# A change to a kernel

A Trainium2 kernel in raw Bass. Each change is traced through the code before it is run; then its result is given, and at the end why.

## The inputs

From the reference program:

~~~python
D_MODEL = 1024
BATCH = 1
SEQ = 512
DEPTH = 1
HEAD_DIM = 64
BRANCH_W = D_MODEL // 4
N_BRANCH = 4
N_HEADS = BRANCH_W // HEAD_DIM
SC_K = 3
SB_BLOCK = 128
SSM_GROUPS = 2
SSM_STATE = 64
SSM_CONV_K = 4
SSM_CHUNK = 256
SSM_CONV_DIM = BRANCH_W + 2 * SSM_GROUPS * SSM_STATE
MOBA_BLOCK = 256
MOBA_TOPK = 3
MOBA_QCHUNK = 128
SEQ_MULTIPLE = 256
FFN_HIDDEN = ((8 * D_MODEL + 3 * 256 - 1) // (3 * 256)) * 256
RMS_EPS = 1e-6
W_A_IN = 3 * BRANCH_W
W_B_IN = 3 * BRANCH_W
W_C_IN = BRANCH_W + SSM_CONV_DIM + N_HEADS
W_D_IN = 3 * BRANCH_W
W_G_IN = N_BRANCH * D_MODEL
IN_SPLITS = [W_A_IN, W_A_IN + W_B_IN, W_A_IN + W_B_IN + W_C_IN,
             W_A_IN + W_B_IN + W_C_IN + W_D_IN]
N_IN = W_A_IN + W_B_IN + W_C_IN + W_D_IN + W_G_IN
CHUNK = 64
EPS = 1e-6
ATT_HEADS = 16
ATT_KV_HEADS = 2
ATT_GROUP = ATT_HEADS // ATT_KV_HEADS
ATT_WIDTH = ATT_HEADS * HEAD_DIM
KV_WIDTH = ATT_KV_HEADS * HEAD_DIM
WINDOW = 128
WINDOW_CHUNKS = WINDOW // CHUNK
ROPE_THETA = 500000.0
def setup_inputs(seed=0):
    out = dict(first_inputs(seed))
    for name, value in second_inputs(seed + 1).items():
        if name != "x":
            out[name + "_2"] = value
    return out
def setup_inputs(seed=0):
    import zlib
    import numpy as np
    out = dict(_drawn_inputs(seed))
    spreads = {}
    factors = {'ssm_conv_b': 4.486,
     'ssm_norm_g': 6.155,
     'norm2_g': 4.616,
     'final_g': 2.75,
     'norm_g_2': 3.039,
     'b_merge_2': 24.563,
     'att_sinks_2': 64.0,
     'sg_b_2': 2.889,
     'sg_ln_g_2': 8.0,
     'sg_ln_b_2': 28.96}
    for name, (base, spread) in spreads.items():
        noise = np.random.default_rng([zlib.crc32(name.encode()), seed]).standard_normal(out[name].shape)
        drawn = base * np.exp(spread * noise) if base else spread * noise
        out[name] = __import__('jax').numpy.asarray(drawn.astype(out[name].dtype))
    for name, factor in factors.items():
        out[name] = (out[name] * factor).astype(out[name].dtype)
    return out
~~~

## The kernel

This version passes the check below. Parts that the changes do not touch are left out, as marked.

~~~python
import numpy as np
import concourse.bass as bass
from concourse import mybir
from contextlib import ExitStack
SEQ, DM = 512, 1024
P = 128
KD = DM // P
TT = SEQ // P
HEADS, DH = 4, 64
BW = HEADS * DH
FFN = 2816
FT = FFN // P
FFN_PARTS = (8, 8, 6)
EPS = 1e-6
NEG = -1e30
UC = 256
# ... lines 17 to 35 left out
RBANK = [(0, 0), (1, 0), (2, 0), (1, 384)]
QREG = [(1152, 128), (896, 256), (512, 384), (0, 512)]
# ... lines 38 to 44 stand in the diff
    AX = mybir.AxisListType
    EXP_LN, EXP_TANH = "natural_log_exp_and_others", "exp_and_others"
    ctx = ExitStack()
    with ctx:
        base = (nc.sbuf_base + 31) // 32 * 32
        def place(name, shape, kb, dt=f32):
            return nc.alloc_sbuf_tensor_at(name, shape, dt, offset=base + int(kb * KB))
        sems = {}
        def sem(name):
            if name not in sems:
                sems[name] = ctx.enter_context(nc.semaphore(name))
            return sems[name]
# ... lines 57 to 67 left out
        sml = place("sml", [P, 256], 113)
        R = place("R", [P, SEQ], 114)
        Z0 = 116.0
# ... lines 71 to 126 left out
        cs2 = place("cs2", [P, 2, SEQ], 48)
# ... lines 128 to 131 left out
        sgh = place("sgh", [P, KD, SEQ], Z0, f32r)
        sgl = place("sgl", [P, KD, SEQ], Z0 + 16, f32r)
# ... lines 134 to 139 stand in the diff
        za = place("za", [P, 4, SEQ], Z0 + 56)
        za_last = place("za_last", [P, 2, SEQ], Z0 + 28)
        k2 = place("k2", [P, 2, SEQ], Z0 + 64)
        v2 = place("v2", [P, TT, GW], Z0 + 68)
        wp = place("wp", [P, 3, 2, 256], Z0 + 70)
# ... lines 145 to 148 left out
        zb = place("zb", [P, 2, SEQ], Z0 + 68)
        sgt = place("sgt", [P, 2, SEQ], Z0 + 72)
# ... lines 151 to 157 stand in the diff
        g4t = place("g4t", [P, 2, SEQ], D0 + 1.5)
# ... lines 159 to 172 left out
        def pcol(name, i, n=1):
            return prm[:, PAR[name][0] + i:PAR[name][0] + i + n]
        ss = sml[:, 0:4]
        rcol = sml[:, 4:8]
# ... lines 177 to 187 left out
        mls = sml[:, 140:144]
        mrl = sml[:, 144:148]
        wmx = sml[:, 148:154]
        wnm = sml[:, 154:160]
        wls = sml[:, 160:166]
        wes = sml[:, 166:172]
        bns = sml[:, 172:220]
# ... lines 195 to 204 stand in the diff
            return ap.bitcast(f32)
        def outer(row):
            return row.rearrange("p (c q) -> p c q", q=P)[:, 0::3, :]
        def halves(bank, row):
            return (outer(row), outer(bank[0:64, :])), (row[:, P:3 * P], bank[64:P, P:3 * P])
        def head_rows(h):
            return slice(64 * (h % 2), 64 * (h % 2) + 64)
# ... lines 212 to 214 left out
        def cols(w, c0, n, k0=0, k=KD):
# ... lines 216 to 227 left out
        n_e0 = _n
        n_qz = n_e0 + 1
        n_vs = n_qz + 8
        n_ga = n_vs + 4
        n_uz = n_ga + 8
        n_gs = n_uz + 8
        n_o2 = n_gs + 8
# ... lines 235 to 240 stand in the diff
            return 16 * sum(dmas(m) for m in range(n % 2, n + 1, 2))
        block = ctx.enter_context(nc.Block())
        @block.sync
        def _(sp):
            sp.dma_start(ident, cst1[:, 0:P]).then_inc(sem("start_in"), 16)
            sp.dma_start(prm[:, :], par).then_inc(sem("start_in"), 16)
# ... lines 247 to 249 left out
            def load(n, src, dst=None):
                sp.dma_start(raw[:, n % 2] if dst is None else dst, src).then_inc(sem(f"raw_in{n % 2}"), 16)
            def slot_free(n):
                if n >= 2:
                    sp.wait_ge(sem("lo_done"), 2 * (n - 1))
            a_cols = (IN_XA, IN_BG, IN_CG, IN_X, IN_BC, IN_Z, IN_QD, IN_KD, IN_VD, IN_QB, IN_KB, IN_VB)
            for n, c in enumerate(a_cols):
                slot_free(n)
                load(n, cols(w_in, c, UC))
                if n == 0:
                    for q in range(4):
                        load_x(q)
                    sp.dma_start(c1[:, P:], cst1[:, P:]).then_inc(sem("c1_in"), 16)
                if n == 1:
                    sp.dma_start(wdt_in[:, :, :], cols(w_in, IN_DT, HEADS)).then_inc(sem("wdt_in"), 16)
            def stream(n0, count, sources):
                with sp.Fori(0, count // 2) as i:
                    for j in range(2):
# ... lines 268 to 271 left out
                        sp.wait_ge(sem("lo_done"), 2 * u + 2 * (n0 - 1))
                        for src, dst in parts:
                            sp.dma_start(dst, src).then_inc(sem(f"raw_in{slot}"), 16)
# ... lines 275 to 278 left out
            for q, br in enumerate(ORDER):
                stream(n_b0 + 4 * q, 4, both(tiles_of(w_in, IN_G + br * DM), tiles_of(w_branch[br], 0, 0, 2, raw_b)))
            stream(n_c0, 4, both(tiles_of(w_o, 0)))
            sp.wait_ge(sem("tile_done"), tiles_before(n_c0))
            sp.dma_start(cs2[:, :, :], cst2a.rearrange("p (a s) -> p a s", a=2)).then_inc(sem("c2_in"), 16)
# ... lines 284 to 290 stand in the diff
                                                  for c, at in ((0, 0), (FFN, P))])
                half = part // 2
                stream(n0 + part, 4, both(tiles_of(w_down, 0, h0, half), tiles_of(w_down, 0, h0 + half, part - half, raw, half)))
            slot_free(n_e0)
            for k in (0, 4):
                load(n_e0, cols(w_in2, I2_K, UC, k, 4), raw[:, n_e0 % 2, k:k + 4])
            sp.wait_ge(sem("tile_done"), tiles_before(n_e0))
            sp.dma_start(sgw[:, :, :], sg_w.rearrange("g i j -> i g j")).then_inc(sem("sgw_in"), 16)
            def stream_pairs(n0, first, second):
                with sp.Fori(0, 4) as p:
                    for j, (w, c0) in enumerate((first, second)):
# ... lines 302 to 304 left out
                        sp.wait_ge(sem("lo_done"), 4 * p + 2 * (n0 + j - 1))
                        sp.dma_start(raw[:, slot], src).then_inc(sem(f"raw_in{slot}"), 16)
# ... lines 307 to 312 left out
            for t in range(TT):
                if t == 1:
                    sp.wait_ge(sem("out_act"), 1)
                else:
                    sp.wait_ge(sem("out_dve"), max(t, 1))
                sp.dma_start(out[t * P:(t + 1) * P, :], ot[:, t, :]).then_inc(sem("o_out"), 16)
            sp.wait_ge(sem("o_out"), 64)
# ... lines 320 to 352 left out
        for st, at in enumerate((24, 33)):
            MIX.setdefault(at, []).append(("swap", st))
# ... lines 355 to 357 left out
        @block.tensor
# ... lines 359 to 368 stand in the diff
                    pe.wait_ge(sem("hi_done"), n + 1)
                half = (3 * kts // 2 + 1) // 2
                for k in range(kts):
# ... lines 372 to 377 left out
                    mm(bank[:, :], w, xh[:, k, :], start=(k == 0), stop=False)
                    mm(bank[:, :], w, xl[:, k, :], start=False, stop=False)
                    if hook and k == half - 1:
# ... lines 381 to 383 left out
                for k in range(kts):
# ... lines 385 to 392 stand in the diff
                    t = i if per_bank == TT else (T % 2) * per_bank + i
                    o = bank[:, i * w_cols:(i + 1) * w_cols]
                    for k in range(KD):
                        w, tok = slice(c0, c0 + w_cols), slice(t * P, (t + 1) * P)
                        mm(o, hh[:, k, tok], whi[:, s, k, w], start=(k == 0), stop=False)
                        mm(o, hl[:, k, tok], whi[:, s, k, w], start=False, stop=False)
                        last = mm(o, hh[:, k, tok], wlo[:, s, k, w], start=False, stop=(k == KD - 1))
# ... lines 400 to 476 left out
            def st_mn(g):
# ... lines 478 to 480 left out
                mm(M[1][:, :], ones, msq[:, g, :], start=True, stop=True).then_inc(sem("ysum_ps"), 1)
            def st_mo1(h):
                if h == 0:
                    pe.wait_ge(sem("tile_free"), tiles_before(9))
# ... lines 485 to 520 left out
                    pe.wait_ge(sem("tile_free"), tiles_before(12))
# ... lines 522 to 584 left out
            for f, (n0, part, h0) in enumerate(ffn_units):
                if f == 0:
                    gemm_fm(tiles_before(n0), n0, n0 % 2, hh, hl, KD, 0, True, ready=("h2_lo", 0))
                    pe.wait_ge(sem("acc0"), KD)
                    mm(M[0][:, :], ones, acc0[:, :], start=True, stop=True).then_inc(sem("norm_ps"), 1)
# ... lines 590 to 603 left out
            mm(M[1][:, :], ones, acc2[:, :], start=True, stop=True).then_inc(sem("norm_ps"), 1)
# ... lines 605 to 614 left out
            def turn_keys():
                pe.wait_ge(sem("rcol_read"), 1)
                pe.wait_ge(sem("tile_free"), tiles_before(n_e0) + 2)
# ... lines 618 to 623 left out
            def w_scores(s):
                m, c = s // TT, s % TT
                if s % 8 == 0:
# ... lines 627 to 641 stand in the diff
                pe.wait_ge(sem("w_p"), s + 1)
                if s >= 1:
                    pe.wait_ge(sem("w_pt"), s)
                for h in range(2):
                    for kb_ in keys_of(c):
                        last = nc.tensor.transpose(M[2][:, (2 * h + kb_) * P:(2 * h + kb_ + 1) * P],
                                                   wp[:, s % 3, h, kb_ * P:(kb_ + 1) * P], ident)
                last.then_inc(sem("w_t"), 1)
            def w_values(s):
                m, c = s // TT, s % TT
                pe.wait_ge(sem("w_pt"), s + 1)
                if c == 0 and m >= 1:
                    pe.wait_ge(sem("w_o"), m)
                kv = m // 4
# ... lines 656 to 729 left out
        def _(act):
# ... lines 731 to 743 left out
            def link(ins):
                links[0] += 1
                ins.then_inc(sem("act_link"), 1)
                act.wait_ge(sem("act_link"), links[0])
# ... lines 748 to 755 left out
            for m in range(KD):
                act.wait_ge(sem("xT_ps"), m + 1)
                fn(hh[:, m, :], (G + M)[m][:, :], ACT.Copy, scale=pcol("g1", m)).then_inc(sem("h_hi"), 1)
# ... lines 759 to 762 left out
            for t in range(TT):
                if t >= 1:
                    act.wait_ge(sem("ss"), t)
                fn(sqjunk[:, :], xtm[:, t, :], ACT.Square, accum_out=ss[:, t:t + 1]).then_inc(sem("ss"), 1)
            act.wait_ge(sem("ss"), TT)
            rsqrt(rcol, ss, DM).then_inc(sem("rcol"), 1)
            fn(ealog, pcol("alog", 0, 4), ACT.Exp).then_inc(sem("ealog"), 1)
# ... lines 770 to 773 left out
            def st_dtT():
                act.wait_ge(sem("dt_abs"), 1)
                fn(dta, dta, ACT.Exp, scale=-1.0).then_inc(sem("dt_exp"), 1)
# ... lines 777 to 783 left out
            def st_mh1(h):
                act.wait_ge(sem("seg"), h + 1)
                fn(dec[:, :], dec[:, :], ACT.Exp).then_inc(sem("decay"), 1)
# ... lines 787 to 818 left out
            def st_st1(h):
# ... lines 820 to 827 left out
                fn(stl[:, :], stl[:, :], ACT.Exp, scale=-1.0).then_inc(sem("st_exp"), 1)
                act.wait_ge(sem("st_exp"), h + 1)
                fn(stl[:, :], stl[:, :], ACT.Ln, bias=1.0).then_inc(sem("st_ln"), 1)
# ... lines 831 to 835 left out
            def st_st2(h):
                act.wait_ge(sem("st_arg"), h + 1)
                fn(stl[:, :], stl[:, :], ACT.Exp).then_inc(sem("st_we"), 1)
            def st_st3(h):
                out_hi(M[3], "st_o", yh[0], "yb_hi", h)
            def st_swap(st):
                if st == 0:
                    act.wait_ge(sem("yc_lo"), 2)
                    act.wait_ge(sem("tile_free"), tiles_before(8))
                else:
                    act.wait_ge(sem("mo_s"), HEADS)
                    act.wait_ge(sem("tile_free"), tiles_before(11))
                for half, whole in ((qs, (qd, qb)[st]), (ks, (kd, kb)[st])):
                    for to in (0, 64):
                        act.dma_start(half[to:to + 64, :, :], whole[64 - to:P - to, :, :]).then_inc(sem("swapped"), 16)
# ... lines 851 to 867 left out
                            act.wait_ge(sem("tile_free"), tiles_before(5) + i - 3)
# ... lines 869 to 879 left out
            for i in range(N_B):
                n = n_b0 + i
                for j in range(2):
# ... lines 883 to 885 left out
                    act.wait_ge(sem("tile_free"), tiles_before(n) + 2 * j + 1)
                    sigmoid(gt[:, t % 2, :], gt[:, t % 2, :], 0.5).then_inc(sem("gate"), 1)
                    if i // 4 == 3:
                        m = t - 24
                        act.wait_ge(sem("m_sum"), m + 1)
                        fn(mh[:, m, :], merged[:, m, :], ACT.Copy, scale=0.5).then_inc(sem("m_hi"), 1)
                    run_mix(stages, 24 + t)
            for p in range(4):
                for j in range(2):
# ... lines 895 to 897 left out
                    act.wait_ge(sem("tile_free"), tiles_before(n_c0) + m + 1)
# ... lines 899 to 901 left out
                    fn(hh[:, m, :], xT[:, m, :], ACT.Copy, scale=pcol("g2", m)).then_inc(sem("h2_hi"), 1)
            act.preload_act_table_set(EXP_LN)
            act.wait_ge(sem("norm_ps"), 1)
            rsqrt(R[:, :], M[0][:, :], DM).then_inc(sem("R2"), 1)
            for f, (n0, part, h0) in enumerate(ffn_units):
# ... lines 907 to 910 left out
                        act.wait_ge(sem("tile_free"), 4 * i + tiles_before(n) + 1)
# ... lines 912 to 917 left out
                for m in range(KD):
# ... lines 919 to 921 left out
                    act.wait_ge(sem("tile_free"), tiles_before(n) + m % 2 + 1)
# ... lines 923 to 925 left out
                    fn(sq2[:, m % 2, :], xT[:, m, :], ACT.Square, scale=pcol("fg", m)).then_inc(sem("sq12"), 1)
                    fn(hh[:, m, :], xT[:, m, :], ACT.Copy, scale=fgng[:, m:m + 1]).then_inc(sem("h3_hi"), 1)
# ... lines 928 to 931 left out
            fn(r2[:, :], r1[:, :], ACT.Exp, scale=-1.0).then_inc(sem("r1_sq"), 1)
            act.wait_ge(sem("r1_sq"), 1)
            fn(r1[:, :], r1[:, :], ACT.Exp, scale=-0.5).then_inc(sem("r1"), 1)
            act.wait_ge(sem("n3_var"), 1)
            rsqrt(r2[:, :], r2[:, :], DM).then_inc(sem("r2"), 1)
            act.preload_act_table_set(EXP_TANH)
# ... lines 938 to 949 stand in the diff
                    act.wait_ge(sem("w_v"), s - 1)
# ... lines 951 to 956 left out
            def w_out(s):
                if s % TT == TT - 1:
                    m = s // TT
                    act.wait_ge(sem("w_o"), m + 1)
                    fn(ath[:, m, :], att_t[:, :], ACT.Copy).then_inc(sem("at_hi"), 1)
            def w_slot(limit):
# ... lines 963 to 967 left out
                if 0 <= i - 3 < STEPS:
                    w_turned(i - 3)
                if i < STEPS:
                    w_exp(i)
                pos[0] += 1
            def swap_halves(tiles, T):
# ... lines 974 to 981 stand in the diff
                    act.wait_ge(sem("za"), m - 1)
                sigmoid(za_e[:, m % 2, :], za_tile(m)).then_inc(sem("za_e"), 1)
            swap_halves(1, tiles_before(n_e0) + 1)
            for p in range(4):
                n = n_qz + 2 * p
# ... lines 987 to 996 stand in the diff
                            attention_gate(2 * p)
# ... lines 998 to 1008 left out
            for t in range(TT):
                act.wait_ge(sem("tile_free"), tiles_before(n_vs + 4))
                fn(vg[:, t, :], vg[:, t, :], ACT.Gelu).then_inc(sem("vs_act"), 1)
            act.wait_ge(sem("ln_var"), 1)
            fn(lrs, lrs, ACT.Sqrt).then_inc(sem("ln_rs"), 1)
            def gates(n0, buf, i0, bias0):
                for p in range(4):
                    for u in range(2):
                        if n0 != n_ga or p + u > 0:
                            split(n0 + 2 * p + u + 1)
                        if u == 0:
                            for j in range(2):
                                m = 2 * p + j
                                act.wait_ge(sem("tile_free"), tiles_before(n0 + 2 * p) + j + 1)
                                fn(buf[:, j, :], buf[:, j, :], ACT.Sigmoid, bias=pcol("bm", bias0 + m)).then_inc(sem("gm_act"), 1)
# ... lines 1024 to 1033 left out
                    act.wait_ge(sem("tile_free"), tiles_before(n) + j + 1)
# ... lines 1035 to 1037 left out
                    act.wait_ge(sem("tile_free"), tiles_before(n + 1) + j + 1)
# ... lines 1039 to 1053 left out
                    act.wait_ge(sem("tile_free"), tiles_before(n_o2) + m + 1)
# ... lines 1055 to 1061 left out
            rsqrt(rcol, M[0][:, 0:TT], DM).then_inc(sem("R4"), 1)
            act.wait_ge(sem("R4"), 1)
            act.wait_ge(sem("o_copied"), KD)
            fn(ot[:, 1, :], ot[:, 1, :], ACT.Copy, scale=rcol[:, 1:2]).then_inc(sem("out_act"), 1)
        @block.vector
        def _(dve):
            v = nc.vector
            tt, ts, stt = v.tensor_tensor, v.tensor_scalar, v.scalar_tensor_tensor
            links = [0]
            def link(ins):
                links[0] += 1
                ins.then_inc(sem("dve_link"), 1)
                dve.wait_ge(sem("dve_link"), links[0])
            def tile_ready(T):
                dve.wait_ge(sem("tile_done"), T + 1)
# ... lines 1077 to 1085 stand in the diff
                tile_ready(T)
                for i, (t, dst) in enumerate(dsts):
                    last = ts(dst, G[T % 4][:, i * w:(i + 1) * w], rcol[:, t:t + 1], None, ALU.mult)
                last.then_inc(sem("tile_free"), 1)
            dve.wait_ge(sem("start_in"), 32)
            for m in range(KD):
# ... lines 1092 to 1094 left out
                for g in {0: (0,), KD - 1: (1, 2, 3)}.get(m, ()):
                    v.tensor_copy(xT[:, g, :], G[g][:, :]).then_inc(sem("xg_kept"), 1)
            ts(half_c, pcol("cw", 0, 20), 0.5, None, ALU.mult)
            tt(fgng, pcol("fg", 0, 8), pcol("ng2", 0, 8), ALU.mult)
            dve.wait_ge(sem("rcol"), 1)
# ... lines 1100 to 1118 left out
            def silu_out(i, dst, val):
                dve.wait_ge(sem("sig"), i + 1)
                stt(out=dst, in0=etmp[:, :], scalar=1.0, in1=val, op0=ALU.add, op1=ALU.mult).then_inc(sem("silu"), 1)
# ... lines 1122 to 1130 left out
            def st_dt():
                dve.wait_ge(sem("dt_ps"), 1)
                tt(dtf[:, :], M[0][:, :], R[:, :], ALU.mult).then_inc(sem("dt_f"), 1)
            def st_dtT():
# ... lines 1135 to 1154 left out
                stt(out=adt.rearrange("p (t h) -> p t h", h=HEADS), in0=dtv.rearrange("p (t h) -> p t h", h=HEADS), scalar=-1.0,
                    in1=ealog.unsqueeze(1).broadcast_to((P, TT, HEADS)), op0=ALU.mult, op1=ALU.mult).then_inc(sem("adt"), 1)
            def spread(h):
# ... lines 1158 to 1161 left out
                wide = a.broadcast_to((P, TT, P))
                link(v.tensor_copy(adtb[:, :, :], wide))
                tt(adtb_l[:, :, :], wide, as_f32(adtb[:, :, :]), ALU.subtract).then_inc(sem("adtb"), 1)
# ... lines 1165 to 1214 left out
            def st_mo1(h):
# ... lines 1216 to 1227 left out
                ts(mnm, mmx, -1.0, None, ALU.mult).then_inc(sem("mo_nm"), 1)
# ... lines 1229 to 1303 left out
            for i in range(N_B):
                n, br = n_b0 + i, i // 4
                for j in range(2):
# ... lines 1307 to 1309 left out
                    tt(g, G[T % 4][:, :], R[:, :], ALU.mult).then_inc(sem("tile_free"), 1)
# ... lines 1311 to 1314 left out
                            .then_inc(sem("tile_free"), 1)
                    else:
                        stt(out=g, in0=g, scalar=1.0, in1=G[(T + 1) % 4][:, :], op0=ALU.add, op1=ALU.mult)\
                            .then_inc(sem("tile_free"), 1)
                        dve.wait_ge(sem("tile_free"), T + 2)
# ... lines 1320 to 1329 left out
            def accumulate(acc, sq, m, name):
                if m == 0:
                    v.tensor_copy(acc[:, :], sq[:, 0, :]).then_inc(sem(name), 1)
                else:
                    dve.wait_ge(sem(name), m)
                    tt(acc[:, :], acc[:, :], sq[:, m % 2, :], ALU.add).then_inc(sem(name), 1)
            def add_residual(T, m):
                tile_ready(T)
                tt(xT[:, m, :], xT[:, m, :], G[T % 4][:, :], ALU.add).then_inc(sem("tile_free"), 1)
# ... lines 1339 to 1346 left out
            def hidden_pair(i, n0, h0, before):
                for j in range(2):
# ... lines 1349 to 1352 left out
                    tt(fg_t[:, s, :], G[T % 4][:, :], R[:, :], ALU.mult).then_inc(sem("tile_free"), 1)
                    dve.wait_ge(sem("tile_done"), 4 * i + T + 2)
                    tt(fu_t[:, s, :], G[(T + 1) % 4][:, :], R[:, :], ALU.mult).then_inc(sem("tile_free"), 1)
                    dve.wait_ge(sem("tile_free"), 4 * i + T + 2)
                    dve.wait_ge(sem("gate_act"), 2 * i + h0 + j + 1)
                    tt(fu_t[:, s, :], fu_t[:, s, :], fg_t[:, s, :], ALU.mult).then_inc(sem("dve_link"), 1)
                    dve.wait_ge(sem("dve_link"), 4 * i + before + 2 * j + 1)
                    ts(flat(ah), fu_t[:, s, :], 1.0, None, ALU.mult).then_inc(sem("dve_link"), 1)
                    dve.wait_ge(sem("dve_link"), 4 * i + before + 2 * j + 2)
                    tt(flat(al), fu_t[:, s, :], as_f32(flat(ah)), ALU.subtract).then_inc(sem("act_lo"), 1)
            for f, (n0, part, h0) in enumerate(ffn_units):
# ... lines 1364 to 1367 left out
                if f < len(FFN_PARTS) - 1:
                    with dve.Fori(0, 2) as i:
                        for q in range(4):
                            tile = xT[:, bass.ds(4 * i + q, 1), :].rearrange("p a s -> p (a s)")
                            dve.wait_ge(sem("tile_done"), 4 * i + T0 + q + 1)
                            tt(tile, tile, G[(T0 + q) % 4][:, :], ALU.add).then_inc(sem("tile_free"), 1)
                    dve.wait_ge(sem("tile_free"), T0 + KD)
# ... lines 1375 to 1384 left out
            link(v.memset(rope_t[:, :, :], 0.0))
            dve.wait_ge(sem("r1_sq"), 1)
            tt(r2[:, :], M[1][:, :], r2[:, :], ALU.mult).then_inc(sem("n3_var"), 1)
            dve.wait_ge(sem("r1"), 1)
# ... lines 1389 to 1398 stand in the diff
                last = stt(out=xT[:, m, :], in0=xT[:, m, :], scalar=pcol("fg", m), in1=r1[:, :], op0=ALU.mult, op1=ALU.mult)
            link(last)
            dve.wait_ge(sem("rcol_ps"), 1)
            v.tensor_copy(rcol, M[2][:, :].rearrange("p (t c) -> p t c", t=TT)[:, :, 0]).then_inc(sem("rcol_read"), 1)
            dve.wait_ge(sem("wT_ps"), 1)
            for b in range(2):
                last = v.tensor_copy(wT[:, 4 * b:4 * b + 4, :].rearrange("p g i -> p (g i)"), M[b][:, :])
# ... lines 1406 to 1451 stand in the diff
                    m = s // TT
                    dve.wait_ge(sem("w_v"), s + 1)
                    tt(att_t[:, :], M[3][:, :], za_tile(m), ALU.mult).then_inc(sem("w_o"), 1)
# ... lines 1455 to 1459 left out
            def w_slot(limit):
# ... lines 1461 to 1474 stand in the diff
                    dve.wait_ge(sem("za_e"), m + 1)
                    stt(out=za_tile(m), in0=za_e[:, m % 2, :], scalar=1.0, in1=za_tile(m), op0=ALU.add, op1=ALU.mult)\
                        .then_inc(sem("za"), 1)
                dve.wait_ge(sem("za"), 2 * p + 2)
            for p in range(4):
                n = n_qz + 2 * p
                lim = W_PER * p
                for u in range(2):
                    for j in range(2):
                        m, T = 2 * p + j, tiles_before(n + u) + j
                        w_slot(lim)
# ... lines 1486 to 1492 stand in the diff
                        tile_ready(T)
# ... lines 1494 to 1502 stand in the diff
            for p in range(4):
                n = n_vs + p
                for j in range(2):
                    T = tiles_before(n) + j
                    w_slot(STEPS)
                    w_slot(STEPS)
# ... lines 1509 to 1515 stand in the diff
                        gate_attention(3)
            while pos[0] < STEPS + 5:
                w_slot(STEPS)
            def layer_norm_stats():
# ... lines 1520 to 1528 left out
                v.reciprocal(lrs, lrs).then_inc(sem("ln_var"), 1)
                dve.wait_ge(sem("ln_rs"), 1)
            def layer_norm(t):
                link(ts(vg[:, t, :], vg[:, t, :], mv[:, 2 * t:2 * t + 1], lrs[:, t:t + 1], ALU.subtract, ALU.mult))
                link(tt(vg[:, t, :], vg[:, t, :], lng[:, :], ALU.mult))
                tt(vg[:, t, :], vg[:, t, :], lnb[:, :], ALU.add).then_inc(sem("vb_ready"), 1)
            def gates(n0, buf, second):
                for p in range(4):
# ... lines 1537 to 1543 left out
                    for j in range(2):
# ... lines 1545 to 1547 left out
                        if not second:
                            tt(y2[:, m, :], G[T % 4][:, :], buf[:, j, :], ALU.mult).then_inc(sem("tile_free"), 1)
                            dve.wait_ge(sem("tile_free"), T + 1)
                        else:
                            tt(buf[:, j, :], G[T % 4][:, :], buf[:, j, :], ALU.mult).then_inc(sem("tile_free"), 1)
                            dve.wait_ge(sem("tile_free"), T + 1)
                            tt(y2[:, m, :], y2[:, m, :], buf[:, j, :], ALU.add).then_inc(sem("y2_sum"), 1)
# ... lines 1555 to 1557 left out
            for p in range(4):
# ... lines 1559 to 1563 left out
                for j in range(2):
# ... lines 1565 to 1567 left out
                    ins = tt(d.rearrange("p (t i) -> p t i", t=TT), M[m % 2][:, :].rearrange("p (t i) -> p t i", t=TT),
                             bsb[:, m, :].unsqueeze(1).broadcast_to((P, TT, P)), ALU.add)
                    ins.then_inc(sem("mixed"), 1)
# ... lines 1571 to 1578 left out
            for m in range(KD):
                T = tiles_before(n_o2) + m
                add_residual(T, m)
                dve.wait_ge(sem("tile_free"), T + 1)
                if m >= 2:
                    dve.wait_ge(sem("o_ps"), m - 1)
                ts(fo[:, m % 2, :], xT[:, m, :], pcol("fg2", m), None, ALU.mult).then_inc(sem("fo"), 1)
# ... lines 1586 to 1589 left out
            for t in (0, 2, 3):
                ts(ot[:, t, :], ot[:, t, :], rcol[:, t:t + 1], None, ALU.mult).then_inc(sem("out_dve"), 1)
def constants():
    i = np.arange(P)
    f = np.float32
    upper = np.concatenate([(i[:, None] <= i[None, :]).astype(f), np.ones((P, 3 * P), f)], 1)
    cst1 = np.concatenate([np.eye(P, dtype=f), upper, (i[:, None] < i[None, :]).astype(f),
                           (i[:, None] > i[None, :]).astype(f),
                           np.where(i[None, :] > i[:, None], f(NEG), f(0)).astype(f)], 1)
    half = 8
    inv = f(500000.0) ** (-(np.arange(half, dtype=f) * f(2.0)) / f(16))
# ... lines 1601 to 1616 stand in the diff
    import concourse.bacc as bacc
    from concourse.bass_utils import run_bass_kernel_spmd
    col = lambda a: np.asarray(a).reshape(-1, P).T
    row = lambda a: np.broadcast_to(np.asarray(a).reshape(1, -1), (P, np.asarray(a).size))
    par = np.ascontiguousarray(np.concatenate([
        col(norm1_g), col(conv_a_w), col(ssm_conv_w), col(ssm_conv_b), col(ssm_norm_g),
# ... lines 1623 to 1632 stand in the diff
    }
    arrays = {k: np.ascontiguousarray(v) for k, v in arrays.items()}
    nc = bacc.Bacc("TRN2", target_bir_lowering=False, num_devices=1)
    ins = [nc.dram_tensor(k, v.shape, mybir.dt.from_np(v.dtype), kind="ExternalInput").ap() for k, v in arrays.items()]
    out = nc.dram_tensor("out", (SEQ, DM), mybir.dt.float32, kind="ExternalOutput").ap()
    build_program(nc, *ins, out)
    r = run_bass_kernel_spmd(nc, [arrays], core_ids=[0])
    return np.asarray(r.results[0]["out"]).reshape(1, SEQ, DM)
~~~

## The check

Each version is built for the chip and then run in the instruction-level simulator with its race detector on. The run must end, and the outputs must be finite and agree with the reference within bounds. A version can fail by a data race, a semaphore race, a deadlock, NaN or inf, wrong values, a read of memory that it has not written, or a refusal by the build. The simulator fills memory that was never written with NaN and refuses most reads of bytes that still belong to an earlier tile. The race detector takes semaphore waits and drains, with what follows from them, as order. Queue order serves between TensorE's matmuls and transposes, except in the row-tile case below; on another engine it does not order a compute instruction's write after an earlier compute instruction's read, whatever the distance. It also counts as data races, when nothing orders them, two engines on one PSUM bank and 32-partition quadrant, reads included; two matmuls from different row tiles of one tiling mode into one bank and quadrant; and two Pool instructions in which different Q7 cores both read or both write the same 16 partitions, the cores being counted from each operand's start partition. A wait on an engine's compute instruction covers its earlier compute instructions. Most reads of SBUF or PSUM bytes last written under another tensor's name are refused, padding included.

## Change 1, to the kernel above

~~~diff
--- before.py
+++ after.py
@@ -38,7 +38,7 @@
 QBANK = [(1, 384), (2, 0), (1, 0), (0, 0)]
 BANKS = [(0, 512, 0), (1, 512, 512), (2, 256, 0)]
 RUNS = [(0, 0, 0, 512), (1, 0, 512, 384), (2, 0, 896, 256), (1, 384, 1152, 128)]
-def build_program(nc, x, par, cst1, cst2a, cst2b, w_in, w_branch, w_o, w_gu, w_down, w_in2, sg_w, sg_b, ln_g,
+def build_program(nc, x, par, cst1, cst2a, w_in, w_branch, w_o, w_gu, w_down, w_in2, sg_w, sg_b, ln_g,
                   ln_b, w_ao, w_so, w_o2, out):
     f32, f32r = mybir.dt.float32, mybir.dt.float32r
     ALU, ACT = mybir.AluOpType, mybir.ActivationFunctionType
@@ -134,6 +134,7 @@
         vg = place("vg", [P, TT, DM], Z0 + 32)
         rope_q = place("rope_q", [P, 2, SEQ], Z0 + 32)
         rope_t = place("rope_t", [P, 2, SEQ], Z0 + 36)
+        rope_s = place("rope_s", [P, 2, SEQ], Z0 + 40)
         za_e = place("za_e", [P, 2, SEQ], Z0 + 12)
         y2 = place("y2", [P, KD, SEQ], Z0 + 48)
         q2 = place("q2", [P, 4, SEQ], Z0 + 48)
@@ -151,7 +152,6 @@
         y2h = place("y2h", [P, KD, SEQ], Z0 + 32, f32r)
         y2l = place("y2l", [P, KD, SEQ], Z0 + 64, f32r)
         D0 = Z0 + 82.25
-        perm = place("perm", [P, P + 256], D0)
         bsb = place("bsb", [P, 8, P], D0 + 1.5)
         wT = place("wT", [P, 8, P], D0 + 5.5)
         sgw = place("sgw", [P, 8, P], Z0 + 70)
@@ -195,10 +195,20 @@
         mv = sml[:, 220:228]
         lrs = sml[:, 228:232]
         half_c = sml[:, 232:252]
+        less_sink = sml[:, 132:148]
         one_of_32 = sml[:, 252:256]
-        G = [ctx.enter_context(nc.psum_tensor(f"gemm{i}", [P, 512], f32)) for i in range(4)]
-        M = [ctx.enter_context(nc.psum_tensor(f"mix{i}", [P, 512], f32)) for i in range(4)]
+        G = [ctx.enter_context(nc.psum_tensor(f"gemm{i}", [P, 512], f32)) for i in range(2)]
+        gemm23 = ctx.enter_context(nc.psum_tensor("gemm23", [P, 1024], f32))
+        G = G + [gemm23[:, 0:512], gemm23[:, 512:1024]]
+        mix01 = ctx.enter_context(nc.psum_tensor("mix01", [P, 1024], f32))
+        M = [mix01[:, 0:512], mix01[:, 512:1024]] + [ctx.enter_context(nc.psum_tensor(f"mix{i}", [P, 512], f32)) for i in (2, 3)]
         STEPS, W_PER = KD * TT, 6
+        def w_bank(s):
+            return (mix01, gemm23)[s % 2][:, :].rearrange("p (h c) -> p h c", h=2)[:, :, 0:192]
+        def w_cols(s, i):
+            return (mix01, gemm23)[s % 2][:, 448 + 4 * i:448 + 4 * i + 2]
+        def w_from(s):
+            return 64 if s % TT == 0 else 0
         def za_tile(m):
             return za[:, m % 4, :] if m < 6 else za_last[:, m - 6, :]
         def as_f32(ap):
@@ -235,6 +245,10 @@
         N_UNITS = n_o2 + 4
         def tiles_before(n):
             return 2 * n + 2 * min(max(n - n_b0, 0), N_B)
+        def bank_of(T):
+            return G[T % 2] if tiles_before(n_qz) <= T < tiles_before(n_ga + 1) else G[T % 4]
+        def free_before(T):
+            return T - 1 if tiles_before(n_qz) <= T < tiles_before(n_ga + 2) else T - 3
         def raw_count(n):
             def dmas(m):
                 return 2 if n_b0 <= m < n_c0 or n_d0 <= m <= n_e0 else 1
@@ -284,7 +298,6 @@
             sp.dma_start(lng[:, :], ln_g.partition_broadcast(P)).then_inc(sem("c2_in"), 16)
             sp.dma_start(lnb[:, :], ln_b.partition_broadcast(P)).then_inc(sem("c2_in"), 16)
             sp.wait_ge(sem("m_lo"), KD)
-            sp.dma_start(perm[:, :], cst2b).then_inc(sem("c2_in"), 16)
             sp.dma_start(bsb[:, :, :].rearrange("p g i -> p (g i)"), sg_b.partition_broadcast(P)).then_inc(sem("c2_in"), 16)
             for n0, part, h0 in ffn_units:
                 stream(n0, part, lambda u, slot: [(cols(w_gu, (u + h0) * P + c, P), raw[:, slot, :, at:at + P])
@@ -359,10 +372,10 @@
         def _(pe):
             mm = nc.tensor.matmul
             def gemm_fm(T, n, s, xh, xl, kts, col, first, whi_=whi, wlo_=wlo, hook=None, ready=None, turn=None):
-                bank = G[T % 4] if isinstance(T, int) else G[T[1]]
+                bank = bank_of(T) if isinstance(T, int) else G[T[1]]
                 Tv = T if isinstance(T, int) else T[0]
                 if not isinstance(T, int) or T >= 4:
-                    pe.wait_ge(sem("tile_free"), Tv - 3)
+                    pe.wait_ge(sem("tile_free"), free_before(T) if isinstance(T, int) else Tv - 3)
                 else:
                     pe.wait_ge(sem("xg_kept"), T + 1)
                 if first:
@@ -385,8 +398,8 @@
                     last = mm(bank[:, :], wlo_[:, s, k, col:col + P], xh[:, k, :], start=False, stop=(k == kts - 1))
                 last.then_inc(sem("tile_done"), 1)
             def gemm_tm(T, n, c0, w_cols, per_bank, hook=None):
-                bank, s = G[T % 4], n % 2
-                pe.wait_ge(sem("tile_free"), T - 3)
+                bank, s = bank_of(T), n % 2
+                pe.wait_ge(sem("tile_free"), free_before(T))
                 pe.wait_ge(sem("hi_done"), n + 1)
                 pe.wait_ge(sem("lo_done"), 2 * n + 2)
                 for i in range(per_bank):
@@ -627,15 +640,17 @@
                     pe.wait_ge(sem("q_ready"), s // 8 + 1)
                 if s == 0:
                     pe.wait_ge(sem("k_ready"), 1)
-                if s >= 1:
-                    pe.wait_ge(sem("w_s"), s)
+                if s >= 2:
+                    pe.wait_ge(sem("w_p"), s - 1)
                 kv = m // 4
-                for h in range(2):
-                    r = slice(64 * h, 64 * h + 64)
-                    k0 = max(c - 1, 0) * P
-                    o = P if c == 0 else 0
-                    last = mm(M[h][:, o:256], q2[r, m % 4, c * P:(c + 1) * P], k2[r, kv, k0:(c + 1) * P],
-                              start=True, stop=True)
+                for i in range(2):
+                    n = 2 * c + i
+                    k0 = max(n - 2, 0)
+                    lo = 64 * (k0 + 2 - n)
+                    for h in range(2):
+                        r = slice(64 * h, 64 * h + 64)
+                        last = mm(w_bank(s)[64 * i:64 * i + 64, h, lo:192], q2[r, m % 4, n * 64:n * 64 + 64],
+                                  k2[r, kv, k0 * 64:n * 64 + 64], start=True, stop=True)
                 last.then_inc(sem("w_ps"), 1)
             def w_turn(s):
                 m, c = s // TT, s % TT
@@ -938,12 +953,13 @@
             pos = [0]
             def w_exp(s):
                 act.wait_ge(sem("w_nm"), s + 1)
-                b = 2 * (s % 3)
-                c0 = P if s % TT == 0 else 0
+                b, m = 2 * (s % 3), s // TT
                 for h in range(2):
-                    fn(wp[:, s % 3, h, c0:256], wp[:, s % 3, h, c0:256], ACT.Exp, bias=wnm[:, b + h:b + h + 1],
-                       accum_out=wls[:, b + h:b + h + 1])
-                fn(wes[:, b:b + 2], wes[:, b:b + 2], ACT.Exp).then_inc(sem("w_e"), 1)
+                    p = w_bank(s)[:, h, w_from(s):]
+                    fn(p, p, ACT.Exp, bias=wnm[:, b + h:b + h + 1], accum_out=wls[:, b + h:b + h + 1])
+                for h in range(2):
+                    last = fn(w_cols(s, 1)[:, h:h + 1], pcol("sink", 2 * m + h), ACT.Exp, bias=wnm[:, b + h:b + h + 1])
+                last.then_inc(sem("w_e"), 1)
             def w_turned(s):
                 act.wait_ge(sem("w_t"), s + 1)
                 if s >= 2:
@@ -974,8 +990,12 @@
                 act.wait_ge(sem("tile_free"), T)
                 for r in (0, 64):
                     for a, b in ((0, 8), (8, 0)):
-                        act.dma_start(rope_t[r + a:r + a + 8, 0:tiles, :], rope_q[r + b:r + b + 8, 0:tiles, :])\
-                            .then_inc(sem("rope_in"), 16)
+                        if tiles == 2:
+                            act.dma_start(rope_t[r + a:r + a + 8, :, :], rope_s[r + b:r + b + 8, :, :]).then_inc(sem("rope_in"), 16)
+                        else:
+                            for kv in range(2):
+                                act.dma_start(rope_t[r + a:r + a + 8, kv, :], rope_s[64 * kv + b:64 * kv + b + 8, 0, :])\
+                                    .then_inc(sem("rope_in"), 16)
             def attention_gate(m):
                 act.wait_ge(sem("tile_free"), tiles_before(n_qz + m // 2 * 2 + 1) + m % 2 + 1)
                 if m >= 2:
@@ -987,10 +1007,10 @@
                 lim = W_PER * p
                 for u in range(2):
                     for j in range(2):
+                        if u == 1 and j == 0:
+                            swap_halves(2, tiles_before(n) + 2)
                         w_slot(lim)
                         if j == 0:
-                            if u == 1:
-                                swap_halves(2, tiles_before(n) + 2)
                             split(n + u + 1)
                             w_slot(lim)
                         if u == 1 and j == 1:
@@ -1077,9 +1097,9 @@
             def scaled(T, dst, scale=None):
                 tile_ready(T)
                 if scale is None:
-                    ins = tt(dst, G[T % 4][:, :], R[:, :], ALU.mult)
+                    ins = tt(dst, bank_of(T)[:, :], R[:, :], ALU.mult)
                 else:
-                    ins = stt(out=dst, in0=G[T % 4][:, :], scalar=scale, in1=R[:, :], op0=ALU.mult, op1=ALU.mult)
+                    ins = stt(out=dst, in0=bank_of(T)[:, :], scalar=scale, in1=R[:, :], op0=ALU.mult, op1=ALU.mult)
                 ins.then_inc(sem("tile_free"), 1)
                 dve.wait_ge(sem("tile_free"), T + 1)
             def scaled_tm(T, dsts, w):
@@ -1389,10 +1409,19 @@
             dve.wait_ge(sem("r2"), 1)
             tt(R[:, :], r1[:, :], r2[:, :], ALU.mult).then_inc(sem("R3"), 1)
             T = tiles_before(n_e0)
-            dve.wait_ge(sem("c2_in"), 80)
+            dve.wait_ge(sem("c2_in"), 64)
             tile_ready(T)
             dve.wait_ge(sem("R3"), 1)
-            tt(rope_q[:, 0, :], G[T % 4][:, :], R[:, :], ALU.mult).then_inc(sem("tile_free"), 1)
+            for i in range(2):
+                last = tt(cs2[:, i, :], cs2[:, i, :], R[:, :], ALU.mult)
+            link(last)
+            stt(out=rope_s[:, 0, :], in0=G[T % 4][:, :], scalar=DH ** -0.5, in1=cs2[:, 1, :], op0=ALU.mult, op1=ALU.mult)
+            for kv in range(2):
+                for half in range(2):
+                    r = slice(64 * kv, 64 * kv + 64)
+                    last = stt(out=k2[64 * half:64 * half + 64, kv, :], in0=G[T % 4][r, :], scalar=DH ** -0.5, in1=cs2[r, 0, :],
+                               op0=ALU.mult, op1=ALU.mult)
+            last.then_inc(sem("tile_free"), 1)
             tile_ready(T + 1)
             tt(wpt[:, 0, :], G[(T + 1) % 4][:, :], R[:, :], ALU.mult).then_inc(sem("tile_free"), 1)
             for m in range(KD):
@@ -1406,46 +1435,37 @@
             last.then_inc(sem("wT_read"), 1)
             dve.wait_ge(sem("wT_read"), 1)
             v.memset(wT[64:P, :, 0:64], 0.0).then_inc(sem("wT_ready"), 1)
-            def rope(i, tiles):
-                dve.wait_ge(sem("rope_in"), 64 * (i + 1))
-                wide = lambda a: cs2[:, a, :].unsqueeze(1).broadcast_to((P, tiles, SEQ))
-                tt(rope_t[:, 0:tiles, :], rope_t[:, 0:tiles, :], wide(1), ALU.mult)
-                link(tt(rope_q[:, 0:tiles, :], rope_q[:, 0:tiles, :], wide(0), ALU.mult))
+            v.memset(wp[0:64, :, :, 192:256], 0.0)
+            v.memset(wp[64:P, :, :, 0:64], 0.0)
+            link(ts(less_sink, pcol("sink", 0, 16), -1.0, None, ALU.mult))
             def finish_keys():
-                rope(0, 1)
-                for kv in range(2):
-                    for half in range(2):
-                        r = slice(64 * kv, 64 * kv + 64)
-                        last = tt(k2[64 * half:64 * half + 64, kv, :], rope_q[r, 0, :], rope_t[r, 0, :], ALU.add)
+                dve.wait_ge(sem("rope_in"), 128)
+                dve.wait_ge(sem("tile_free"), tiles_before(n_e0) + 1)
+                tt(k2[:, :, :], k2[:, :, :], rope_t[:, :, :], ALU.add)
                 dve.wait_ge(sem("v2_ps"), 1)
                 last = v.tensor_copy(v2[:, :, :].rearrange("p t c -> p (t c)"), M[2][:, :])
                 last.then_inc(sem("k_ready"), 1)
                 dve.wait_ge(sem("k_ready"), 1)
             pos = [0]
-            mask = perm[:, P:P + 256]
             def w_soft(s):
-                m, c = s // TT, s % TT
-                b, sl = 2 * (s % 3), s % 3
-                c0 = P if c == 0 else 0
+                b, m = 2 * (s % 3), s // TT
                 dve.wait_ge(sem("w_ps"), s + 1)
+                if s % TT == 0:
+                    link(v.memset(w_bank(s)[0:64, :, 64:P], NEG))
+                link(v.reduce_max(w_cols(s, 0), w_bank(s)[:, :, w_from(s):], AX.X))
+                stt(out=wnm[:, b:b + 2], in0=w_cols(s, 0), scalar=-1.0, in1=less_sink[:, 2 * m:2 * m + 2],
+                    op0=ALU.mult, op1=ALU.min).then_inc(sem("w_nm"), 1)
+            def w_norm(s):
+                b, sl, lo = 2 * (s % 3), s % 3, w_from(s)
+                dve.wait_ge(sem("w_e"), s + 1)
+                link(tt(w_cols(s, 2), w_cols(s, 1), wls[:, b:b + 2], ALU.add))
+                link(v.reciprocal(wls[:, b:b + 2], w_cols(s, 2)))
                 if s >= 3:
                     dve.wait_ge(sem("w_t"), s - 2)
-                for h in range(2):
-                    last = tt(wp[:, sl, h, c0:256], M[h][:, c0:256], mask[:, c0:256], ALU.add)
-                last.then_inc(sem("w_s"), 1)
-                dve.wait_ge(sem("w_s"), s + 1)
-                link(v.reduce_max(wmx[:, b:b + 2], wp[:, sl, :, c0:256], AX.X))
-                link(tt(wmx[:, b:b + 2], wmx[:, b:b + 2], pcol("sink", 2 * m, 2), ALU.max))
-                link(ts(wnm[:, b:b + 2], wmx[:, b:b + 2], -1.0, None, ALU.mult))
-                tt(wes[:, b:b + 2], wnm[:, b:b + 2], pcol("sink", 2 * m, 2), ALU.add).then_inc(sem("w_nm"), 1)
-            def w_norm(s):
-                b, sl = 2 * (s % 3), s % 3
-                c0 = P if s % TT == 0 else 0
-                dve.wait_ge(sem("w_e"), s + 1)
-                link(tt(wls[:, b:b + 2], wls[:, b:b + 2], wes[:, b:b + 2], ALU.add))
-                link(v.reciprocal(wls[:, b:b + 2], wls[:, b:b + 2]))
-                for h in range(2):
-                    last = ts(wp[:, sl, h, c0:256], wp[:, sl, h, c0:256], wls[:, b + h:b + h + 1], None, ALU.mult)
+                for i in range(2):
+                    r = slice(64 * i, 64 * i + 64)
+                    last = tt(wp[r, sl, :, 64 * i + lo:64 * i + 192], w_bank(s)[r, :, lo:],
+                              wls[r, b:b + 2].unsqueeze(2).broadcast_to((64, 2, 192 - lo)), ALU.mult)
                 last.then_inc(sem("w_p"), 1)
             def w_out(s):
                 if s % TT == TT - 1:
@@ -1461,14 +1481,14 @@
                 i = pos[0]
                 if i >= limit and limit < STEPS:
                     return
+                if i < STEPS:
+                    w_soft(i)
                 if 0 <= i - 1 < STEPS:
                     w_norm(i - 1)
                 if 0 <= i - 5 < STEPS:
                     w_rest(i - 5)
                 if 0 <= i - 4 < STEPS:
                     w_out(i - 4)
-                if i < STEPS:
-                    w_soft(i)
                 pos[0] += 1
             def gate_attention(p):
                 for m in (2 * p, 2 * p + 1):
@@ -1486,7 +1506,7 @@
                         if j == 0:
                             w_slot(lim)
                         if u == 1 and j == 0:
-                            rope(1 + p, 2)
+                            dve.wait_ge(sem("rope_in"), 128 + 64 * (p + 1))
                             b = 2 * p % 4
                             tt(q2[:, b:b + 2, :], rope_q[:, :, :], rope_t[:, :, :], ALU.add).then_inc(sem("q_ready"), 1)
                             dve.wait_ge(sem("q_ready"), p + 1)
@@ -1494,9 +1514,11 @@
                         if u == 0:
                             if p == 0 and j == 0:
                                 finish_keys()
-                            stt(out=rope_q[:, j, :], in0=G[T % 4][:, :], scalar=DH ** -0.5, in1=R[:, :], op0=ALU.mult, op1=ALU.mult)\
-                                .then_inc(sem("tile_free"), 1)
+                            tt(rope_s[:, j, :], bank_of(T)[:, :], cs2[:, 1, :], ALU.mult)
+                            tt(rope_q[:, j, :], bank_of(T)[:, :], cs2[:, 0, :], ALU.mult).then_inc(sem("tile_free"), 1)
                         else:
+                            if 4 <= m < 6:
+                                dve.wait_ge(sem("w_o"), m - 3)
                             scaled(T, za_tile(m), 0.5)
                         if p >= 1 and u == 0 and j == 1:
                             gate_attention(p - 1)
@@ -1509,7 +1531,7 @@
                     tile_ready(T)
                     for i in range(2):
                         t = (T % 2) * 2 + i
-                        last = ts(vg[:, t, p * UC:(p + 1) * UC], G[T % 4][:, i * UC:(i + 1) * UC], rcol[:, t:t + 1], None, ALU.mult)
+                        last = ts(vg[:, t, p * UC:(p + 1) * UC], bank_of(T)[:, i * UC:(i + 1) * UC], rcol[:, t:t + 1], None, ALU.mult)
                     last.then_inc(sem("tile_free"), 1)
                     dve.wait_ge(sem("tile_free"), T + 1)
                     if p == 0 and j == 1:
@@ -1601,16 +1623,9 @@
     ang = np.arange(SEQ, dtype=f)[None, :] * inv[:, None].astype(f)
     cos, sin = np.ones((64, SEQ), f), np.zeros((64, SEQ), f)
     cos[0:8] = cos[8:16] = np.cos(ang)
-    sin[0:8], sin[8:16] = -np.sin(ang), np.sin(ang)
-    swap = np.zeros((P, P), f)
-    for h in range(2):
-        for d in range(half):
-            swap[64 * h + d + half, 64 * h + d] = swap[64 * h + d, 64 * h + d + half] = 1
-    win = np.zeros((P, 256), f)
-    win[0:64, 192:256] = NEG
-    win[64:128, 0:64] = NEG
+    sin[0:8], sin[8:16] = np.sin(ang), -np.sin(ang)
     cst2a = np.concatenate([np.tile(cos, (2, 1)), np.tile(sin, (2, 1))], 1)
-    return cst1, cst2a, np.concatenate([swap, win], 1)
+    return cst1, cst2a
 def kernel(x, norm1_g, w_in, conv_a_w, ssm_conv_w, ssm_conv_b, ssm_dt_bias, ssm_a_log, ssm_d, ssm_norm_g, w_branch,
            w_o, norm2_g, w_gate_up, w_down, final_g, norm_g_2, w_in_2, b_merge_2, att_sinks_2, sg_w_2, sg_b_2,
            sg_ln_g_2, sg_ln_b_2, w_att_out_2, w_sg_out_2, w_o_2, final_g_2):
@@ -1623,10 +1638,10 @@
         np.repeat(np.asarray(ssm_d).reshape(2, 2).T, 64, axis=0), col(norm2_g), col(final_g), col(norm_g_2), col(b_merge_2),
         col(final_g_2), row(att_sinks_2), row(ssm_dt_bias), row(ssm_a_log),
         np.full((P, 1), EPS, np.float32)], axis=1))
-    cst1, cst2a, cst2b = constants()
+    cst1, cst2a = constants()
     a = np.asarray
     arrays = {
-        "x": a(x)[0], "par": par, "cst1": cst1, "cst2a": cst2a, "cst2b": cst2b, "w_in": a(w_in)[0], "w_branch": a(w_branch)[0],
+        "x": a(x)[0], "par": par, "cst1": cst1, "cst2a": cst2a, "w_in": a(w_in)[0], "w_branch": a(w_branch)[0],
         "w_o": a(w_o)[0], "w_gu": a(w_gate_up)[0], "w_down": a(w_down)[0], "w_in2": a(w_in_2)[0], "sg_w": a(sg_w_2)[0],
         "sg_b": a(sg_b_2).reshape(-1), "ln_g": a(sg_ln_g_2).reshape(-1), "ln_b": a(sg_ln_b_2).reshape(-1),
         "w_ao": a(w_att_out_2)[0], "w_so": a(w_sg_out_2)[0], "w_o2": a(w_o_2)[0],
~~~

### Trace

1. Hunks in order.
   - `cst2b` and `perm` go, with their DMA. The `c2_in` target falls from 80 to 64.
   - `rope_s` appears at Z0+40, 4 KiB. `less_sink` is `sml[:, 132:148]`.
   - G[2], G[3] become halves of `gemm23`, and M[0], M[1] halves of `mix01`. `w_bank`, `w_cols`, `w_from`, `bank_of` and `free_before` are new.
   - PE: `gemm_fm` and `gemm_tm` use the new bank and wait. `w_scores` issues four 64-row matmuls.
   - ACT: `w_exp` works in place in PSUM, `swap_halves` reads `rope_s`, and the call moves ahead of a slot.
   - DVE: `cs2` is premultiplied by R, k2 is written at the key tile, `wp` gets zero corners, `w_soft` and `w_norm` are rewritten and swapped in the slot, and a `w_o` wait is added for m = 4, 5.
   - Host: the sine signs flip.

2. PSUM space. gemm0, gemm1, gemm23 (2), mix01 (2), mix2 and mix3 make 8 banks of 2 KiB. Each matmul stays in one bank: h picks the first or second 512 columns, and `lo:192` lies inside. `w_cols` sits at 448 to 458 of the pair's first bank, clear of 0:192.

3. Bank rotation. n_b0 = 12 with 16 units, n_c0 = 28, n_d0 = 32, then 22+12 units, so n_e0 = 66 and `tiles_before` = 132+32 = 164. The key tile is G[0] and 165 is G[1]. Tile 166 uses G[0] with `free_before` 165, so 164 is freed. Tile 167 waits for 166, so 165 is freed. n_ga = 79 gives 190, 191 in G[0], G[1]. Tile 192 returns to `T % 4` = 0 and waits for 191, so 190 is freed. Tile 193 waits for 192. Tile 194 is G[2] and waits for 191, which is tile 190 freed by DVE after `while pos[0] < STEPS + 5`; the last odd step's `w_norm` is before it. The visible `G[T % 4]` in `gates` reads the second unit, T ≥ 192, where both formulas agree. The gate-tile read at 190 is left out; `scaled` would use `bank_of`.

4. Does gemm23 at s = 1 meet an old reader? Tiles 162, 163 were freed before 164, and score 0 waits `k_ready`, issued after them on DVE and after the wT copies from M[0], M[1]. Both pairs are clear.

5. Score shapes. c = 0: i = 0 gives n = 0, lo = 128, 64 keys; i = 1 gives n = 1, lo = 64, 128 keys. c = 2: n = 4, 5, k0 = 2, 3, lo = 0, 192 keys. For c = 0 rows 0:64, columns 64:128 get no score, and `v.memset(w_bank(s)[0:64, :, 64:P], NEG)` fills them, linked before `reduce_max`. Everything read from `w_from` is written. Row tiles: h = 0 reads rows 0:64 and writes the first bank; h = 1 writes the second. The two i share a row tile and differ in partitions, so no two row tiles meet in a bank. Each matmul has `start=True` and accumulates nothing.

6. Reuse of a pair. Score s waits `w_p` ≥ s-1, which is `w_norm(s-2)` complete, the last reader. ACT's exp(s) follows `w_nm`, and DVE returns to that pair only after `w_e`. Between the two DVE works on `w_soft(s+1)` and `w_norm(s-1)`, both the other pair, or G[0], G[1], M[3]. No collision is seen.

7. Operand legality. The Trainium skill's PSUM page says a VectorE instruction may take only one PSUM tensor input. `stt(wnm, w_cols(s,0), less_sink)`, `tt(w_cols(s,2), w_cols(s,1), wls)` and `tt(wp, w_bank, wls)` each have one. All writes into PSUM are fp32.

8. Same-engine hazards. `w_cols(s,0)` is rewritten after the stt of s-2 read it; the links in `w_norm(s-2)`, in slot s-1, come after that stt and complete it. `wls` is read by a linked tt before the reciprocal writes it. ACT's accumulation into slot s%3 follows `w_nm` s+1, which comes after `w_norm(s-3)`. `wnm` is overwritten after `w_e` of s-3 was awaited. `wp` waits `w_t` ≥ s-2. All are ordered.

9. Are the `wp` contents right? Bank column j maps to 64i + j. For c ≥ 1, rows 0:64 fill 0:192 and rows 64: fill 64:256; the zero corners fill 192:256 and 0:64. For c = 0 the turn needs 128:256: rows 0:64 have 64:192 plus the corner, rows 64: have 128:256. The corners overlay `sgw` (Z0+70), whose PE readers are finished by `wT_ps`.

10. Softmax value: wnm = min(-max, -sink); the sink term is exp(sink + wnm), added to the row sum. That equals the old formula. `less_sink` is linked and ends at 148, where `wmx` starts; it overlays, among others, `mls` and `mrl`, used in the first layer.

11. Rope. `rope_t[d] = rope_s[d+8]` uses sin'[8:16] = -sin, and the other way +sin, as required. R is in `cs2`, linked before use. The head scale moved from q to both parts of k. `rope_t` is zeroed elsewhere by the kept memset. `rope_in`: keys 2·2·2 DMAs = 128; each p adds 64, matching `128 + 64 * (p + 1)`. `rope_s` is rewritten at p = 0 after `finish_keys` waits 128, and at p+1 after p's wait. The query DMAs overwrite `rope_t` after `tile_free` of the second query tile, which is after the k2 add. `rope_q` is rewritten after `q_ready`.

12. `c2_in`: cs2, lng, lnb, bsb make 64. Other waits on it, if any, are left out.

13. Slots and deadlock. p = 1 runs slots 0 to 5, p = 2 runs 6 to 11 (6, 7; 8; 9, 10; 11). For m = 4, `w_o` ≥ 1 needs `w_out(3)`, slot 7: issued. For m = 5, `w_o` ≥ 2 needs `w_out(7)`, slot 11, which is just ahead of that tile. So the wait is met.
   ACT at p = 1: slots 0, 1, 2, then the swap waits for DVE's two query tiles; DVE's slot 2 runs `w_norm(1)`, needing exp(1) from slot 1. That closes.
   Does `w_soft(i)` before `w_norm(i-1)` hang? DVE needs score(i), which needs `w_norm(i-2)`, in slot i-1. That is met, unless PE turns step i-1 ahead of score i. PE's slot order is left out; ACT's lag of 3 for `w_turned` fits a turn at i-3.
   The shorter tile wait lets PE be about one tile behind DVE's slots; the hooks are left out too.

14. Memory at Z0+40..44 and k2's earlier first write at Z0+64: the printed buffers there (vg, y2, y2l, y2h) are written later, and vg's write follows the last `rope_in` wait. Unprinted first-layer buffers cannot be judged.

15. Weighing. No printed line yields a fault. The riskiest new access is PE's score s into a pair that ACT and DVE used in place; `pe.wait_ge(sem("w_p"), s - 1)` closes it. The remaining doubt is the unseen PE slot order and old tenants of the moved bytes. The forecast is a pass.

Verdict before the run: it passes the check (chance of passing: 76 in 100).

### Result

The version passed the check. It also gave the right result on a Trainium2 chip.

## Why change 1 passed

A near version failed with a data race:

~~~text
PsumBankConflict: PSUM bank conflict (core 0): DVE WRITE(mix01) and the earlier PE WRITE(mix01) both use PSUM bank 4, partitions 0-31, and nothing orders them: the earlier instruction is PE instruction #3928 and engine DVE is only synchronized with PE instructions through #3915.
Prior Instruction I-4756 :  PE Matmult wait:S[k_ready]>=1 out=[dt.float32@mix01_set+128:[[1024, 64], [1, 64]]] in=[dt.float32@k2_134_set:[[1024, 64], [1, 64]], dt.float32@q2_131_set:[[2048, 64], [1, 64]]] start_tensor_calc=True stop_tensor_calc=True tile_size=(64, 64) tile_position=(0, 0) 
[cut]
~~~

From that version to this one (the hunks that bear on the fault; 6 others are left out):

~~~diff
--- before.py
+++ after.py
@@ -198,12 +198,14 @@
         less_sink = sml[:, 132:148]
         one_of_32 = sml[:, 252:256]
-        G = [ctx.enter_context(nc.psum_tensor(f"gemm{i}", [P, 512], f32)) for i in range(4)]
+        G = [ctx.enter_context(nc.psum_tensor(f"gemm{i}", [P, 512], f32)) for i in range(2)]
+        gemm23 = ctx.enter_context(nc.psum_tensor("gemm23", [P, 1024], f32))
+        G = G + [gemm23[:, 0:512], gemm23[:, 512:1024]]
         mix01 = ctx.enter_context(nc.psum_tensor("mix01", [P, 1024], f32))
         M = [mix01[:, 0:512], mix01[:, 512:1024]] + [ctx.enter_context(nc.psum_tensor(f"mix{i}", [P, 512], f32)) for i in (2, 3)]
         STEPS, W_PER = KD * TT, 6
         def w_bank(s):
-            return mix01[:, :].rearrange("p (h c) -> p h c", h=2)[:, :, 256 * (s % 2):256 * (s % 2) + 192]
+            return (mix01, gemm23)[s % 2][:, :].rearrange("p (h c) -> p h c", h=2)[:, :, 0:192]
         def w_cols(s, i):
-            return mix01[:, 464 + 16 * (s % 2) + 4 * i:464 + 16 * (s % 2) + 4 * i + 2]
+            return (mix01, gemm23)[s % 2][:, 448 + 4 * i:448 + 4 * i + 2]
         def w_from(s):
             return 64 if s % TT == 0 else 0
@@ -244,4 +246,8 @@
         def tiles_before(n):
             return 2 * n + 2 * min(max(n - n_b0, 0), N_B)
+        def bank_of(T):
+            return G[T % 2] if tiles_before(n_qz) <= T < tiles_before(n_ga + 1) else G[T % 4]
+        def free_before(T):
+            return T - 1 if tiles_before(n_qz) <= T < tiles_before(n_ga + 2) else T - 3
         def raw_count(n):
             def dmas(m):
@@ -1444,7 +1450,7 @@
             def w_soft(s):
                 b, m = 2 * (s % 3), s // TT
+                dve.wait_ge(sem("w_ps"), s + 1)
                 if s % TT == 0:
                     link(v.memset(w_bank(s)[0:64, :, 64:P], NEG))
-                dve.wait_ge(sem("w_ps"), s + 1)
                 link(v.reduce_max(w_cols(s, 0), w_bank(s)[:, :, w_from(s):], AX.X))
                 stt(out=wnm[:, b:b + 2], in0=w_cols(s, 0), scalar=-1.0, in1=less_sink[:, 2 * m:2 * m + 2],
~~~

The place most easily broken is the new `link(v.memset(w_bank(s)[0:64, :, 64:P], NEG))`: DVE writes the banks and partitions that PE's score matmuls write. `dve.wait_ge(sem("w_ps"), s + 1)` now stands before it, and `w_ps` is raised by the step's last score matmul.

In the near version that wait stood after the memset. The message names a PE write at `mix01_set+128`, 64 columns wide, waiting on `k_ready`. That fits step 0 with i = 0, where lo = 64·(0+2−0) = 128. DVE was synchronized with PE only through #3915, before #3928. The DVE instruction is cut, but it must be the step-0 memset: every later `mix01` write by DVE, the memsets of later steps included, follows step 0's `w_ps` wait, which covers that PE write.

The rule is the PSUM page's and the message's: two engines on one bank and quadrant need an order, whatever the columns.

The near version also kept odd and even steps in the same two banks, at columns 0 and 256. Score s+1 waits only for `w_p` ≥ s, so it could meet ACT work on step s; likely a second conflict, not run alone. Alternating `(mix01, gemm23)[s % 2]` removes it, and `bank_of` with `free_before` keeps the GEMM tiles off `gemm23` meanwhile.

The trace in hindsight. The forecast was right. Steps 3, 4 and 6 decide it: the alternating pairs, the GEMM tiles kept to G[0] and G[1], and `w_p` before reuse. The deciding order was missed: step 5 places the memset only "before `reduce_max`", and step 15's `w_p` line does not apply to steps 0 and 1; the `w_ps` wait ahead of the memset was never named. Step 14 is false in "the printed buffers there (vg, y2, y2l, y2h)": y2 spans Z0+48 to Z0+64, covering neither Z0+40..44 nor k2 at Z0+64..68. Steps 12, 13 and 14 rested partly on left-out lines (other `c2_in` waits, PE slot order, old tenants); the pass settles those doubts for the simulator, and the chip run gave the right result.

To carry over. When an engine starts filling or working in place in a PSUM bank that matmuls write, check that its first write, a memset included, follows the wait on those matmuls, and that the next step's matmuls use another bank or wait, even for disjoint columns.
